# A change to a kernel

A Trainium2 kernel in Tile. Each change is traced through the code before it is run; then its result is given, and at the end why.

## The inputs

From the reference program:

~~~python
D_MODEL = 1024
BATCH = 1
SEQ = 512
DEPTH = 2
CHUNK = 64
Q_BLOCK = 128
N_MIXERS = 2
MEM_LEN = 256
MEM_WIDTH = D_MODEL // 4
MEM_HEADS = 4
MEM_HEAD_DIM = MEM_WIDTH // MEM_HEADS
TOKEN_WIDTH = D_MODEL - MEM_WIDTH
MIX_WIDTH = TOKEN_WIDTH + MEM_WIDTH
DIFF_HEAD_DIM = 64
DIFF_HEADS = TOKEN_WIDTH // (2 * DIFF_HEAD_DIM)
DIFF_PROJ = 3 * TOKEN_WIDTH + MEM_WIDTH
GLA_HEADS = 4
GLA_V_DIM = TOKEN_WIDTH // GLA_HEADS
GLA_K_DIM = GLA_V_DIM // 2
GLA_GATE_RANK = 16
GLA_GATE_TAU = 16.0
GLA_PROJ = 2 * GLA_HEADS * GLA_K_DIM + 2 * TOKEN_WIDTH + GLA_GATE_RANK + MEM_WIDTH
REL_BUCKETS = 32
REL_MAX_DIST = 128
D_FF = ((8 * D_MODEL // 3 + 127) // 128) * 128
CONV_WIDTH = 3
EPS = 1e-6
N_DIFF_LAYERS = (DEPTH + N_MIXERS - 1) // N_MIXERS
N_GLA_LAYERS = DEPTH // N_MIXERS
kernel_name = 'hybrid_diffattn_gla_memxattn_convffn'
_drawn_inputs = setup_inputs
def setup_inputs(seed: int = 0) -> dict:
    key = jax.random.key(seed)
    ks = jax.random.split(key, 21)
    f32 = jnp.float32
    def nrm(k, shape, scale):
        return jax.random.normal(k, shape, f32) * scale
    def gain(k, shape):
        return 1.0 + 0.05 * jax.random.normal(k, shape, f32)
    return {
        'x': nrm(ks[0], (BATCH, SEQ, D_MODEL), 1.0),
        'mem': nrm(ks[1], (BATCH, MEM_LEN, D_MODEL), 1.0),
        'rel_bias': nrm(ks[2], (REL_BUCKETS, DIFF_HEADS), 0.5),
        'attn_norm': gain(ks[3], (DEPTH, D_MODEL)),
        'ffn_norm': gain(ks[4], (DEPTH, D_MODEL)),
        'mem_norm': gain(ks[5], (DEPTH, D_MODEL)),
        'w_in_diff': nrm(ks[6], (N_DIFF_LAYERS, D_MODEL, DIFF_PROJ), D_MODEL ** -0.5),
        'diff_qk_norm': gain(ks[7], (N_DIFF_LAYERS, 2, DIFF_HEAD_DIM)),
        'diff_lambda': nrm(ks[8], (N_DIFF_LAYERS, 4, DIFF_HEAD_DIM), 0.1),
        'diff_out_norm': gain(ks[9], (N_DIFF_LAYERS, 2 * DIFF_HEAD_DIM)),
        'w_in_gla': nrm(ks[10], (N_GLA_LAYERS, D_MODEL, GLA_PROJ), D_MODEL ** -0.5),
        'gla_gate_w': nrm(ks[11], (N_GLA_LAYERS, GLA_GATE_RANK, GLA_HEADS * GLA_K_DIM), GLA_GATE_RANK ** -0.5),
        'gla_gate_b': nrm(ks[12], (N_GLA_LAYERS, GLA_HEADS * GLA_K_DIM), 0.1),
        'gla_out_norm': gain(ks[13], (N_GLA_LAYERS, GLA_V_DIM)),
        'w_mem_kv': nrm(ks[14], (DEPTH, D_MODEL, 2 * MEM_WIDTH), D_MODEL ** -0.5),
        'mem_qk_norm': gain(ks[15], (DEPTH, 2, MEM_HEAD_DIM)),
        'w_out': nrm(ks[16], (DEPTH, MIX_WIDTH, D_MODEL), MIX_WIDTH ** -0.5),
        'w_up': nrm(ks[17], (DEPTH, D_MODEL, 2 * D_FF), D_MODEL ** -0.5),
        'conv_w': nrm(ks[18], (DEPTH, CONV_WIDTH, 2 * D_FF), CONV_WIDTH ** -0.5),
        'conv_b': nrm(ks[19], (DEPTH, 2 * D_FF), 0.02),
        'w_down': nrm(ks[20], (DEPTH, D_FF, D_MODEL), D_FF ** -0.5),
    }
def setup_inputs(seed=0):
    import zlib
    import numpy as np
    out = dict(_drawn_inputs(seed))
    spreads = {}
    factors = {'mem_norm': 8.0,
     'gla_gate_b': 3.493,
     'gla_out_norm': 12.316,
     'mem_qk_norm': 8.0,
     'conv_b': 2.956}
    for name, (base, spread) in spreads.items():
        noise = np.random.default_rng([zlib.crc32(name.encode()), seed]).standard_normal(out[name].shape)
        drawn = base * np.exp(spread * noise) if base else spread * noise
        out[name] = __import__('jax').numpy.asarray(drawn.astype(out[name].dtype))
    for name, factor in factors.items():
        out[name] = (out[name] * factor).astype(out[name].dtype)
    return out
~~~

## The kernel

This version passes the check below. Parts that the changes do not touch are left out, as marked.

~~~python
import math
from bisect import bisect
from collections import deque
from contextlib import ExitStack
from itertools import cycle
import concourse.bass as bass
import concourse.tile as tile
from concourse import mybir
from concourse._compat import with_exitstack
F32 = mybir.dt.float32
F32R = mybir.dt.float32r
I32 = mybir.dt.int32
AF = mybir.ActivationFunctionType
ALU = mybir.AluOpType
AX = mybir.AxisListType
PSUM = bass.MemoryType.PSUM
DRAM = bass.MemoryType.DRAM
D = 1024
S = 512
KT = D // 128
NB = S // 128
MEM = 256
DFF = 2816
NJ = 2 * DFF // 128
EPS = 1e-6
LAM_INIT = 0.8 - 0.6 * math.exp(-0.3 * 0)
WTILE = 1024
GROUPS = (3, 4, 4)
XS = 36
WB = 5
RAWS = 6
DOWN = ((0, "a11"), (0, "s1"), (0, "a12"), (0, "s2"), (0, "s4"), (0, "s3"), (1, "a11"), (0, "a22"),
        (1, "s1"), (1, "s2"), (1, "a12"), (1, "s3"), (1, "s4"), (1, "a22"))
STEPS, FILL = (8, 14, 20, 26), (3.2, 2.5, 1.2, 0.8, 1.3)
K8 = tuple(range(KT))
C4 = tuple(range(4))
PASS = ([[(c, (0, 1, 2)) for c in C4], [(c, (3, 6, 7, 4, 5)) for c in C4]],
        [[(c, (0, 1, 2, 6, 7)) for c in (0, 1, 2)] + [(3, (0, 1, 2))],
         [(c, (3, 4, 5)) for c in (0, 1, 2)] + [(3, (6, 7, 3, 4, 5))]])
def _ffn():
    steps, q = [], 0
    for i, nq in enumerate(GROUPS):
        steps += [("up", t) for t in range(2 * q + (i > 0), 2 * (q + nq) + (i + 1 < len(GROUPS)))]
        steps.append(("down", i))
        q += nq
    return steps
def _pieces():
    plan = []
    def piece(key, name, i, ks, *ranges):
        plan.append((key, name, i, ks, ranges))
# ... lines 51 to 92 left out
    def __init__(self):
        self.q = deque()
        self.credit = 0.0
    def add(self, cost, fn):
        self.q.append((cost, fn))
    def mark(self, name):
        self.q.append((0.0, name))
    def _pop(self):
        cost, fn = self.q.popleft()
        if isinstance(fn, str):
            return fn
        fn()
        self.credit -= cost
        return None
    def fill(self, us):
        self.credit = min(self.credit, 0.0) + us
        while self.q and (self.credit > 0 or isinstance(self.q[0][1], str)):
            self._pop()
    def need(self, name):
        if any(fn == name for _, fn in self.q):
            credit = self.credit
            while self._pop() != name:
                pass
            self.credit = credit
    def flush(self):
        while self.q:
            self._pop()
        self.credit = 0.0
@with_exitstack
def trunk(ctx, tc, head_d, x_t, mem_t, wpack, cols_a_d, cols_d, conv_d, gate_d, rel_bias, diff_lambda, consts, onehot, out):
    nc = tc.nc
    mm = nc.tensor.matmul
    V, A, G = nc.vector, nc.scalar, nc.gpsimd
    perm = ctx.enter_context(tc.tile_pool(name="perm", bufs=1))
    xs = ctx.enter_context(tc.tile_pool(name="xs", bufs=1))
    wp = ctx.enter_context(tc.tile_pool(name="wp", bufs=2))
    cp = ctx.enter_context(tc.tile_pool(name="cp", bufs=4))
    ps = ctx.enter_context(tc.tile_pool(name="ps", bufs=2, space=PSUM))
    dr = ctx.enter_context(tc.tile_pool(name="dr", bufs=1, space=DRAM))
    ctx.enter_context(tc.manual_schedule(engines={mybir.EngineType.PE}))
    def bank(tag):
        return ps.tile([128, 512], F32, name=f"ps_{tag}", tag=tag)
    def xtile():
        return xs.tile([128, S], F32, name="xt", tag="xs", bufs=XS)
    def split_tiles(pool=None, tag="xs", bufs=XS):
        pool = pool or xs
        return (pool.tile([128, S], F32R, name=tag + "h", tag=tag, bufs=bufs),
                pool.tile([128, S], F32R, name=tag + "l", tag=tag, bufs=bufs))
    def small(name, bufs=None):
        return cp.tile([128, 16], F32, name=name, tag=name, bufs=bufs)
    def blk(b, w=128):
        return slice(w * b, w * b + w)
    C = perm.tile([128, 768], F32, name="C")
    ident, U, BEU = C[:, 0:128], C[:, 128:256], C[:, 256:384]
    MP, MF = C[:, 384:512].bitcast(I32), C[:, 512:640].bitcast(I32)
    ones = C[:, 640:768]
    eps = perm.tile([128, 1], F32, name="eps")
    V.memset(eps, EPS)
    def transpose(dst, src):
        n = src.shape[0]
        nc.tensor.transpose(dst, src, ident[:n, :n])
    def tables(name):
        tc.keep_in_program_order(A.preload_act_table_set(name))
    def newton(v, y, t):
        V.tensor_mul(t, y, y)
        V.scalar_tensor_tensor(t, t, -0.5, v, op0=ALU.mult, op1=ALU.mult)
        V.scalar_tensor_tensor(y, t, 1.5, y, op0=ALU.add, op1=ALU.mult)
    def rsqrt(src, n, inv, on_dve=False, y=None):
        v, t = small("rs_v")[:, :n], small("rs_t")[:, :n]
        y = small("rs_y")[:, :n] if y is None else y
        V.tensor_scalar(v, src, inv, EPS, op0=ALU.mult, op1=ALU.add)
# ... lines 164 to 174 left out
    at = [0]
    def split_weights(c, raw, hi, lo, pin=False):
        ins = A.copy(hi[:, c], raw[:, c])
        if pin:
            tc.keep_in_program_order(ins)
        V.tensor_sub(lo[:, c], raw[:, c], hi[:, c].bitcast(F32))
    def raw_tile():
        return wp.tile([128, WTILE], F32, name="raw", tag="raw", bufs=RAWS)
    def load_raw(raw, n):
        nc.sync.dma_start(raw[:, :n], wpack[at[0], :, :n])
        at[0] += 1
        return raw
    wsums = {}
    def make_sum(key, todo):
        n, name = 256 * GROUPS[key[2]], key[4]
        r = wsums.setdefault(key[:4], {})
        v = lambda t: r[t][:, :n]
        if name == "a11":
            for t in ("a11", "s3", "a22", "a12"):
                r[t] = load_raw(raw_tile(), n)
            r["s1"], r["s2"] = raw_tile(), raw_tile()
            G.tensor_add(v("s1"), v("s3"), v("a22"))
            G.tensor_sub(v("s2"), v("s1"), v("a11"))
            G.tensor_sub(v("s3"), v("a11"), v("s3"))
        if name == "s4":
            r["s4"] = r["a12"]
            G.tensor_sub(v("s4"), v("s4"), v("s2"))
        hi, lo = (wp.tile([128, WTILE], F32R, name=t, tag=t, bufs=WB) for t in ("whi", "wlo"))
        split_weights(slice(0, n), r[name], hi, lo)
        return hi, lo
    def make_piece(raws=None, between=None):
        key = plan[len(made)][0]
        if key[0] == "d":
            made.append(make_sum(key, blocks[len(made)]))
            return
        parts = []
        for i, (_, _, kk, _, w) in enumerate(blocks[len(made)]):
            n = len(kk)
            raw = load_raw(raw_tile(), n * w) if raws is None else raws[i]
            hi, lo = (wp.tile([128, WTILE], F32R, name=t, tag=t, bufs=WB) for t in ("whi", "wlo"))
            if between is not None and i == 3:
                between()
            split_weights(slice(0, n * w), raw, hi, lo, len(made) == 2)
# ... lines 218 to 220 left out
    def prefetch(i):
        size = lambda j: 1 if plan[j][0][0] == "d" else len(blocks[j])
        by_block = plan[i][0][0] in "ud"
        while len(made) <= i or (len(made) < len(plan) and (
                sum(map(size, range(i, len(made) + 1))) <= WB if by_block else len(made) < i + 2)):
            make_piece()
    def weights(key, more=True):
        i = used[0]
        assert plan[i][0] == key, (plan[i][0], key)
        if more:
            prefetch(i)
        used[0] += 1
        parts, made[i] = made[i], None
        return parts
    def split(hi, lo, src, gain):
        A.activation(hi, src, AF.Copy, scale=gain)
        V.scalar_tensor_tensor(lo, src, gain, hi.bitcast(F32), op0=ALU.mult, op1=ALU.subtract)
    F = Filler()
    def gemm(sh, sl, nb, key, w, evac, hook=None):
# ... lines 240 to 255 left out
        for b in range(nb):
            for k in range(0, KT, 2):
                F.add(6 * w / 2370.0, lambda b=b, k=k: unit(b, k, k + 2))
    def product(p, parts, n, pairs, ids=None):
        ids = range(len(parts)) if ids is None else ids
        first, last = (ids[0], ids[-1]) if len(ids) == len(parts) else (0, len(parts) - 1)
        for i in ids:
            (hi, lo), (bh, bl) = parts[i], pairs[i]
            mm(p, hi[:, blk(n)], bh, start=i == first, stop=False)
            mm(p, hi[:, blk(n)], bl, start=False, stop=False)
            mm(p, lo[:, blk(n)], bh, start=False, stop=i == last)
    xT = [None] * KT
    xh, xl = [None] * KT, [None] * KT
    xres = dr.tile([KT, 128, S], F32, name="xres")
    bias_d = dr.tile([6, 640], F32, name="bias_d")
    cols_a = perm.tile([128, 32], F32, name="cols_a")
    cols = perm.tile([128, 26], F32, name="cols")
    cv = [perm.tile([128, 4, NJ], F32, name=f"cv{l}") for l in range(2)]
    gw = perm.tile([96, 384], F32, name="gw")
    nlam = perm.tile([128, 1], F32, name="nlam")
    kmT = [perm.tile([128, 2, MEM], F32, name=f"kmT{l}") for l in range(2)]
    vm = [perm.tile([128, 2, MEM], F32, name=f"vm{l}") for l in range(2)]
    r_x = perm.tile([128, 3, 4], F32, name="r_x")
    r_mem = perm.tile([128, 2], F32, name="r_mem")
    def col(i, t=cols):
        return t[:, i:i + 1]
# ... lines 282 to 289 left out
    def group_norm(pool, y, nb, ng, d, on_dve=False):
        ss = small("ss")
        for b in range(0, nb, 2):
            sq = xtile()[:, :2 * ng * d]
            A.activation(sq, y[:, b:b + 2].rearrange("p b n -> p (b n)"), AF.Square)
            V.reduce_sum(ss[:, b * ng:(b + 2) * ng], sq.rearrange("p (g d) -> p g d", d=d), axis=AX.X)
        r = rsqrt(ss[:, :nb * ng], nb * ng, 1.0 / d, on_dve)
        yv = y.rearrange("p b (g d) -> p (b g) d", d=d)
        V.tensor_mul(yv, yv, r.unsqueeze(2).to_broadcast([128, nb * ng, d]))
    def bias_rows(rb, oh, bs):
        for c in (slice(0, 512), slice(512, 640)):
            n = c.stop - c.start
            p = bank("lg")
            mm(p[:6, :n], rb, oh[:, c], start=True, stop=True)
            V.tensor_copy(bs[c.start // 512], p[:6, :n])
    def lam(lv, lp):
        l2 = small("l2")[:, :2]
        lv4 = lv.rearrange("p (a c b) -> p a c b", a=2, c=2)
        V.tensor_mul(lp, lv4[:, :, 0], lv4[:, :, 1])
        V.reduce_sum(l2, lp, axis=AX.X)
        A.activation(l2, l2, AF.Exp)
        V.scalar_tensor_tensor(nlam, l2[:, 1:2], -LAM_INIT, l2[:, 0:1], op0=ALU.add, op1=ALU.subtract)
    tables("natural_log_exp_and_others")
    memT = [xtile() for _ in range(4)]
    first = [bank("mm"), bank("mm"), bank("sm"), bank("sm")]
    def squares(src, acc):
        sq = xtile()
        A.activation(sq, src, AF.Square)
        if acc[0] is not None:
            V.tensor_add(sq, sq, acc[0])
        acc[0] = sq
    def token_rsqrt(tag, sq, nb, y, on_dve=False):
        p = bank(tag)
        for b in range(nb):
            mm(p[:, b:b + 1], sq[:, blk(b)], ones[:, 0:1], start=True, stop=True)
        return rsqrt(p[:, :nb], nb, 1.0 / D, on_dve, y=y)
    def small_vectors():
        for c in (c_dq, c_mq(0), c_mq(1)):
            V.tensor_scalar_mul(c, c, 0.125)
        V.tensor_scalar_mul(c_do, c_do, 1.0 - LAM_INIT)
        for t in range(3):
            V.tensor_scalar_mul(c_go(t), c_go(t), 0.5)
        lam(lv, xtile()[:, 0:128].rearrange("p (a b) -> p a b", a=2))
    E = mybir.EngineType
    load = nc.sync.dma_start
    with tc.tile_pool(name="ini", bufs=1) as ip, tc.manual_schedule(engines={E.Activation, E.DVE, E.Pool, E.SP}):
        idle = ip.tile([128, 512], F32, name="idle")
        rb = ip.tile([32, 6], F32, name="rb")
        oh = ip.tile([32, 640], F32, name="oh")
        bs = xtile()[:6], xtile()[:6, :128]
        lv = xtile()[:, :256]
        G.memset(idle, 0.0)
        p = bank("tp")
        for n in (512, 320):
            mm(p[:, :n], idle[:, 0:128], idle[:, :n], start=True, stop=True)
        raws = [ip.tile([128, WTILE], F32, name=f"raw{i}") for i in range(4)]
        A.dma_start(raws[0][:, blk(0, S)], wpack[0, :, blk(0, S)])
        head = ip.tile([128, 32 + S], F32, name="head")
        for c in (slice(0, 32 + S // 2), slice(32 + S // 2, 32 + S)):
            load(head[:, c], head_d[:, c])
        xT[0] = head[:, 32:]
        for k in range(1, KT):
            xT[k] = xtile()
            load(xT[k], x_t[k])
            load(raws[k // 2][:, blk(k % 2, S)], wpack[k // 2, :, blk(k % 2, S)])
        load(cols_a, cols_a_d)
        at[0] = 4
        load(C[:, 640:768], consts[:, 640:768])
        load(rb, rel_bias)
        load(oh, onehot)
        second = [load_raw(raw_tile(), WTILE) for _ in range(3)]
        load(cols, cols_d)
        load(lv, diff_lambda[0].rearrange("a b -> (a b)").partition_broadcast(128))
        parts, acc, split_w = [], [None], [None]
        made.append(parts)
        def operands(k):
            if k % 2 == 0:
                split_w[0] = [wp.tile([128, WTILE], F32R, name=n, tag=n, bufs=WB) for n in ("whi", "wlo")]
# ... lines 368 to 409 left out
    def mem_squares():
        for i in range(4):
            squares(memT[i], mem_acc)
        sq = mem_acc[0]
        V.tensor_add(sq[:, 0:256], sq[:, 0:256], sq[:, 256:512])
    def mem_kv(l):
        hs, ls = [None] * KT, [None] * KT
        km = [None]
        def operands():
            if l == 0:
                mem_squares()
            km[0] = xtile().rearrange("p (b n) -> p b n", b=2)
            for k in range(KT):
                if k % 2 == 0:
                    mh, ml = split_tiles()
                c = blk(k % 2, 256)
                hs[k], ls[k] = mh[:, c], ml[:, c]
                split(hs[k], ls[k], memT[k // 2][:, c], c_mem(l, k))
        def ev(b, p):
            A.activation(km[0][:, b], p[:, :256], AF.Copy, scale=r_mem[:, b:b + 1])
            A.activation(vm[l][:, b], p[:, 256:], AF.Copy, scale=r_mem[:, b:b + 1])
        def keys():
            F.need(f"kv{l}")
            p = bank("lg")
            for hp in range(2):
                for b in range(2):
                    transpose(p[:, 256 * hp + 128 * b:256 * hp + 128 * b + 128], km[0][:, b, blk(hp)])
            A.activation(kmT[l].rearrange("p a b -> p (a b)"), p, AF.Copy, scale=c_mk(l))
        gemm(hs, ls, 2, ("kv", l), 512, ev,
             (lambda: token_rsqrt("lg", mem_acc[0], 2, r_mem)) if l == 0 else None)
        F.add(0.0, lambda: group_norm(None, km[0], 2, 4, 64))
        F.mark(f"kv{l}")
        return operands, keys
    class MemAttn:
        def __init__(self, pool, l, qm, mix, on_dve):
            self.pool, self.l, self.qm, self.mix, self.on_dve = pool, l, qm, mix, on_dve
            self.live = {}
        def norm(self):
            group_norm(self.pool, self.qm, NB, 4, 64, self.on_dve)
        def queries(self):
            self.qT = [xtile() for _ in range(2)]
            for hp in range(2):
                p = bank("tp")
                for b in range(NB):
                    transpose(p[:, blk(b)], self.qm[:, b, blk(hp)])
                A.activation(self.qT[hp], p, AF.Copy, scale=c_mq(self.l))
        def logits(self, b):
            sm, rc = small("smm")[:, :4], small("rcm")[:, :4]
            pl = bank("lg"), bank("lg")
            for hp in range(2):
                for j in range(2):
                    hh = blk(j, 64)
                    mm(pl[j][:, blk(hp, 256)], self.qT[hp][hh, blk(b)], kmT[self.l][hh, hp], start=True, stop=True)
            for j in range(2):
                nm = small("nmm")
                V.tensor_reduce(nm[:, :2], pl[j].rearrange("p (a b) -> p a b", a=2), axis=AX.X, op=ALU.max,
                                negate=True)
                pe = xtile()
                for hp in range(2):
                    A.activation(pe[:, blk(hp, 256)], pl[j][:, blk(hp, 256)], AF.Exp, bias=nm[:, hp:hp + 1],
                                 accum_out=sm[:, 2 * j + hp:2 * j + hp + 1])
                V.reciprocal(rc[:, blk(j, 2)], sm[:, blk(j, 2)])
                pv = pe.rearrange("p (a b) -> p a b", a=2)
                V.tensor_mul(pv, pv, rc[:, blk(j, 2)].unsqueeze(2).to_broadcast([128, 2, 256]))
                self.live[2 * b + j] = pe
        def turn(self, u):
            pe = self.live[u]
            pt = bank("tp")
            for t in range(4):
                transpose(pt[:, blk(t)], pe[:, blk(t)])
            pT = xtile()
            (V.tensor_copy if self.l or u % 2 == 0 else A.copy)(pT, pt)
            self.live[u] = pT
        def values(self, b):
            if b == 0:
                for hp in range(2):
                    self.mix[6 + hp] = split_tiles() if self.l else split_tiles(self.pool, "mx", 4)
            pT = self.live.pop(2 * b), self.live.pop(2 * b + 1)
            po = bank("sm" if self.l else "tp")
            for hp in range(2):
                for kb in range(2):
                    for j in range(2):
                        mm(po[blk(j, 64), blk(hp)], vm[self.l][:, kb, blk(2 * hp + j, 64)],
                           pT[j][:, blk(2 * hp + kb)], start=kb == 0, stop=kb == 1)
            for hp in range(2):
                mh, ml = self.mix[6 + hp]
                split(mh[:, blk(b)], ml[:, blk(b)], po[:, blk(hp)], 1.0)
    def diff_layer(pool, mix, acc):
        r = r_x[:, 0]
        qm = pool.tile([128, NB, MEM], F32, name="qm", bufs=1)
        v0 = pool.tile([128, NB, 256], F32, name="v0", bufs=1)
        v12 = pool.tile([128, NB, 512], F32, name="v12", bufs=1)
        vs = [v0, v12[:, :, 0:256], v12[:, :, 256:512]]
        qk = {}
        def halves(d0, d1):
            def ev(b, p):
                A.activation(d0[:, b], p[:, :256], AF.Copy, scale=r[:, b:b + 1])
                A.activation(d1[:, b], p[:, 256:], AF.Copy, scale=r[:, b:b + 1])
            return ev
        def project_qk(pr):
            qk[pr] = (pool.tile([128, NB, 256], F32, name="qs", bufs=1),
                      pool.tile([128, NB, 256], F32, name="ks", bufs=1))
            gemm(xh, xl, NB, ("qk", pr), 512, halves(*qk[pr]))
            F.mark(f"qk{pr}")
        heads = {}
        def norms(pr, i):
            F.need(f"qk{pr}")
            group_norm(pool, qk[pr][i], NB, 4, 64)
        def prepare(h):
            pr, j = divmod(h, 2)
            t2 = []
            for src, g, nm in zip(qk[pr], (c_dq, c_dk), ("qT", "kT")):
                dst = pool.tile([128, S], F32, name=nm, bufs=3)
# ... lines 523 to 527 left out
            sm = cp.tile([128, 16], F32, name="smd", tag="smd")
            heads[h] = dict(q=t2[0], k=t2[1], s2=sm.rearrange("p (m b) -> p m b", b=8),
                            nm=small("nmd"), rc=small("rcd"), v=vs[pr], j=j)
        live = {}
        def logits(u):
            h, i = divmod(u, 4)
            H = heads[h]
            nk = 128 * (i + 1)
            s2, nm, rc = H["s2"], H["nm"], H["rc"]
            if i == 0:
                bt = H["bt"] = pool.tile([128, S], F32, name="bt", bufs=2)
                src = bass.AP(tensor=bias_d.tensor, offset=bias_d[h].offset + 1, ap=[[1, 128], [1, 512]])
                nc.sync.dma_start(bt, src)
                G.memset(bt[0:64, 0:64], -1e30)
            e = []
            pls = bank("lg"), bank("lg")
            cuts = (0, nk) if i == 0 else (0, nk // 2, nk)
            for k0, k1 in zip(cuts, cuts[1:]):
                for m in range(2):
                    hh = blk(m, 64)
                    mm(pls[m][:, k0:k1], H["q"][hh, blk(i)], H["k"][hh, k0:k1], start=True, stop=True)
            for m in range(2):
                pl = pls[m]
                em = xtile()
                n1 = nm[:, 2 * i + m:2 * i + m + 1]
                V.tensor_tensor_reduce(
                    out=em[:, :nk], in0=pl[:, :nk], in1=H["bt"][:, 127 + 128 * i::-1], scale=-1.0,
                    scalar=1e38, op0=ALU.add, op1=ALU.min, accum_out=n1)
                A.activation(em[:, :nk], em[:, :nk], AF.Exp, scale=-1.0, bias=n1,
                             accum_out=s2[:, m, i:i + 1])
                e.append(em)
            V.reciprocal(rc[:, 2 * i:2 * i + 1], s2[:, 1, i:i + 1])
            V.tensor_scalar(rc[:, 2 * i + 1:2 * i + 2], rc[:, 2 * i:2 * i + 1],
                            s2[:, 0, i:i + 1], nlam, op0=ALU.mult, op1=ALU.mult)
            V.scalar_tensor_tensor(e[1][:, :nk], e[1][:, :nk], rc[:, 2 * i + 1:2 * i + 2],
                                   e[0][:, :nk], op0=ALU.mult, op1=ALU.add)
            live[u] = e[1]
        def turn(u):
            i = u % 4
            nk = 128 * (i + 1)
            pt = bank("tp")
            for kb in range(i + 1):
                transpose(pt[:, blk(kb)], live[u][:, blk(kb)])
            wT = xtile()
            A.copy(wT[:, :nk], pt[:, :nk])
            live[u] = wT
        def values(u):
            h, i = divmod(u, 4)
            H = heads[h]
            if i == 0:
                F.need(f"v{h // 2}")
                H["po"] = bank("sm")
            po, wT = H["po"], live.pop(u)
            for kb in range(i + 1):
                mm(po[:, blk(i)], wT[:, blk(kb)], H["v"][:, kb, blk(H["j"])], start=kb == 0, stop=kb == i)
            if i == 3:
                rs, ss, sq = small("rs0")[:, :NB], small("ss")[:, :NB], xtile()
                V.reciprocal(rs, H["s2"][:, 0, :NB])
                for b in range(NB):
                    A.activation(sq[:, blk(b)], po[:, blk(b)], AF.Square, scale=rs[:, b:b + 1],
                                 accum_out=ss[:, b:b + 1])
                V.tensor_mul(rs, rs, rsqrt(ss, NB, 1.0 / 128))
                o = H["o"] = pool.tile([128, NB, 128], F32, name="o", bufs=2)
                V.tensor_mul(o, po.rearrange("p (b d) -> p b d", d=128),
                             rs.unsqueeze(2).to_broadcast([128, NB, 128]))
        def finish(h):
            p = bank("tp")
            for b in range(NB):
                transpose(p[:, blk(b)], heads[h]["o"][:, b])
            mh, ml = split_tiles()
            split(mh, ml, p, c_do)
            mix[h] = (mh, ml)
        qk[0] = (pool.tile([128, NB, 256], F32, name="qs", bufs=1),
                 pool.tile([128, NB, 256], F32, name="ks", bufs=1))
# ... lines 602 to 665 left out
    def gla_layer(pool, mix, acc):
        r = r_x[:, 2]
        qm = pool.tile([128, NB, MEM], F32, name="qm", bufs=1)
        q = pool.tile([128, NB, 384], F32, name="q", bufs=1)
        k = pool.tile([128, NB, 384], F32, name="k", bufs=1)
        v = pool.tile([128, NB, 768], F32, name="gv", bufs=1)
        rr = pool.tile([128, NB, 768], F32, name="rr", bufs=1)
        gl = pool.tile([128, NB, 16], F32, name="gl", bufs=1)
# ... lines 674 to 676 left out
        def scales():
            token_rsqrt("sm", acc[0], NB, r_x[:, 2], True)
            V.tensor_scalar_mul(rq[:, :NB], r, 96.0 ** -0.5)
            V.tensor_scalar_mul(rh[:, :NB], r, 0.5)
        def copy(dst, src, b, sc=r):
            A.activation(dst, src, AF.Copy, scale=sc[:, b:b + 1])
        def ev_gl(b, p):
            copy(gl[:, b], p[:, :16], b)
            copy(qm[:, b], p[:, 16:], b)
        def ev_r(b, p, off, w):
            th = xtile()[:, :w]
            d = rr[:, b, off:off + w]
            A.activation(th, p, AF.Tanh, scale=rh[:, b:b + 1])
            copy(d, p, b)
            V.scalar_tensor_tensor(d, th, 1.0, d, op0=ALU.add, op1=ALU.mult)
        def ev0(b, p):
            copy(q[:, b], p[:, :384], b, rq)
            copy(k[:, b, :128], p[:, 384:], b)
        def ev1(b, p):
            copy(k[:, b, 128:], p[:, :256], b)
            copy(v[:, b, :256], p[:, 256:], b)
# ... lines 698 to 725 left out
        sums = []
        for h in range(4):
# ... lines 728 to 734 left out
            sums.append(pool.tile([96, S], F32, name=f"gs{h}", bufs=1))
# ... lines 736 to 744 left out
                ma.turn(2 * t - 1)
            if t > 1:
                ma.values(t - 2)
            if t < 4:
                ma.logits(t)
            F.fill(4.0)
        egs = [xtile()[:96] for _ in range(2)]
        ie, ed, qi, ke, ki = (xtile()[:96] for _ in range(5))
        s = xtile()
        G.memset(s, 0.0)
        sv = s.rearrange("p (b n) -> p b n", b=NB)
        kd, o_, qx, e2 = {}, {}, {}, {}
        def decays(h):
            g, eg = sums[h], egs[h % 2]
            ends = small("hb")[:96, :8].rearrange("p (b c) -> p b c", b=NB)
            e2[h] = small("e2")[:96, :NB]
            g4 = g.rearrange("p (b c n) -> p b c n", b=NB, c=2)
            V.tensor_copy(ends[:, :, 1:2], g4[:, :, 1, 63:64])
            V.tensor_add(ends[:, :, 0:1], g4[:, :, 0, 63:64], g4[:, :, 1, 63:64])
            V.tensor_sub(ed.rearrange("p (c n) -> p c n", n=64),
                         ends.rearrange("p b c -> p (b c)").unsqueeze(2).to_broadcast([96, 8, 64]),
                         g.rearrange("p (c n) -> p c n", n=64))
            A.activation(eg, g, AF.Exp, scale=1.0 / 16)
# ... lines 768 to 770 left out
        def products(h):
# ... lines 772 to 778 left out
            x = qx[h] = pool.tile([96, NB, 192], F32, name="qx", bufs=2)
# ... lines 780 to 786 left out
        def scores(h):
            pp = bank("lg")
            for b in range(NB):
                mm(pp[:, blk(b)], ke[:, blk(b)], qi[:, blk(b)], start=True, stop=True)
            V.copy_predicated(sv, MF.unsqueeze(1).to_broadcast([128, NB, 128]),
                              pp.rearrange("p (b n) -> p b n", b=NB))
        def past_scores(h, b2):
            pp = bank("lg")
            for b in (2 * b2, 2 * b2 + 1):
                mm(pp[:, blk(b % 2, 192)], ki[:, blk(b)], qx[h][:, b], start=True, stop=True)
            pv = pp[:, :384].rearrange("p (b c n) -> p b c n", b=2, c=3)
            V.copy_predicated(
                sv[:, 2 * b2:2 * b2 + 2].rearrange("p b (c n) -> p b c n", c=2),
                MP.rearrange("p (c n) -> p c n", c=2).unsqueeze(1).to_broadcast([128, 2, 2, 64]), pv[:, :, 0:3:2])
            A.copy(sv[0:64, 2 * b2:2 * b2 + 2, 64:128], pv[0:64, :, 1])
        def turn_keys(h):
            pt = bank("tp")
            for b in range(3):
                transpose(pt[:, blk(b, 96)], ed[:, blk(b)])
            kd[h] = pool.tile([128, 3, 96], F32, name="kd", bufs=1)
            A.copy(kd[h].rearrange("p b d -> p (b d)"), pt[:, :288])
        state = {}
        def states(h, b2):
# ... lines 810 to 815 left out
            for b in bs:
                sl = p[:96, blk(b % 2, 192)]
                sn = pool.tile([96, 192], F32, name="st", bufs=4)
# ... lines 819 to 823 left out
        def outputs(h, b2):
            hv = blk(h, 192)
            if b2 == 0:
                o_[h] = pool.tile([128, NB, 192], F32, name="go", bufs=2)
            po = bank("sm")
            for b in (2 * b2, 2 * b2 + 1):
                oc = blk(b % 2, 192)
                mm(po[:, oc], s[:, blk(b)], v[:, b, hv], start=True, stop=b == 0)
                if b:
                    mm(po[:, oc], qx[h][:, b, 0:128], state[b - 1], start=False, stop=True)
            A.copy(o_[h][:, 2 * b2:2 * b2 + 2].rearrange("p b d -> p (b d)"), po[:, :384])
        def gate(pair):
            F.need(f"r{pair}")
            for h in (2 * pair, 2 * pair + 1):
                V.tensor_mul(rr[:, :, blk(h, 192)], rr[:, :, blk(h, 192)], o_[h])
        def finish(pair):
            for t in range(3 * pair, 3 * pair + 3):
                p = bank("tp")
                for b in range(NB):
                    transpose(p[:, blk(b)], rr[:, b, blk(t)])
                mh, ml = split_tiles()
                split(mh, ml, p, c_go(t % 3))
                mix[t] = (mh, ml)
                F.fill(1.2)
# ... lines 848 to 877 left out
        gate(1)
        F.fill(8.0)
        finish(1)
        F.flush()
    def load_x(src):
        for k in range(KT):
            xT[k] = xtile()
            nc.sync.dma_start(xT[k], src[k])
    def update(n, p, gain, acc):
        V.tensor_add(xT[n], xT[n], p)
        if gain is not None:
            settle(n, gain, acc)
    def settle(n, gain, acc):
        xh[n], xl[n] = split_tiles()
        split(xh[n], xl[n], xT[n], gain(n))
        squares(xT[n], acc)
    def out_proj(l, mix, part, acc, late=None):
        got, kk = {}, dict(PASS[l][part])
        turns = cycle(("mm", "mm", "sm", "sm") if late is not None else ("mm", "sm") if acc else ("mm",))
        def unit(n, i):
            c, ks = n // 2, kk[n // 2]
            if i == 0:
                if c not in got:
                    got[c] = weights(("o", l, part, c))
                got["p", n] = bank(next(turns))
            p = got["p", n]
            product(p, got[c], n % 2, [mix[k] for k in ks], (i,))
            if i == len(ks) - 1:
                update(n, p, None if acc is None else (lambda k: c_ffn(l, k)), acc)
        def give(units):
            for u in units:
                F.add(0.65, lambda u=u: unit(*u))
        units = [(2 * c + n, i) for c, ks in PASS[l][part] for n in range(2) for i in range(len(ks))]
        if late is None:
            return give(units)
        early = [u for u in units if u[0] < 4 and kk[u[0] // 2][u[1]] != late]
        give([u for u in early if u[0] < 3])
        return lambda: give([u for u in early if u[0] == 3] + [u for u in units if u not in early])
    def ffn(pool, l, acc):
        rB = pool.tile([128, S], F32, name="rB", bufs=1)
        us = pool.tile([128, 4 * (S + 32)], F32, name="us", bufs=1)
        us = [us[:, blk(i, S + 32)][:, :S + 2] for i in range(4)]
        for u in us:
            G.memset(u[:, 0:2], 0.0)
        nu = [0]
        def up(parts):
            i = nu[0]
            nu[0] += 1
            p = bank("mm" if i % 4 < 2 else "sm")
            product(p, parts, 0, list(zip(xh, xl)))
            return p, us[i % 4]
        def conv(p, u, j):
            V.tensor_mul(u[:, 2:], p, rB)
            c = pool.tile([128, S], F32, name="cvo", bufs=6)
            A.activation(c, u[:, 2:], AF.Identity, scale=cv[l][:, 2, j:j + 1], bias=cv[l][:, 3, j:j + 1])
            V.scalar_tensor_tensor(c, u[:, 1:S + 1], cv[l][:, 1, j:j + 1], c, op0=ALU.mult, op1=ALU.add)
            V.scalar_tensor_tensor(c, u[:, 0:S], cv[l][:, 0, j:j + 1], c, op0=ALU.mult, op1=ALU.add)
            return c
        def row_scales(sq):
            p = bank("tp")
            mm(p, ones, sq, start=True, stop=True)
            v, t = xtile(), xtile()
            A.activation(rB, p, AF.Ln, scale=1.0 / D, bias=eps)
            V.tensor_scalar(v, p, 1.0 / D, EPS, op0=ALU.mult, op1=ALU.add)
            A.activation(rB, rB, AF.Exp, scale=-0.5)
            newton(v, rB, t)
        def middle(n, m, op, prev):
            lo, hi = m[:, blk(0, 256)], m[:, blk(1, 256)]
            def put(dst, src):
                A.copy(dst[:, :, 0:256], src)
                V.tensor_sub(dst[:, :, 256:512], src, dst[:, :, 0:256].bitcast(F32))
            one = lambda t: t.rearrange("p (a b) -> p a b", a=1)
            if n == 0:
                t = pool.tile([128, 4, 256], F32, name="mt", bufs=1)
                b11, t1 = (xs.tile([128, S], F32R, name=x, tag="xs", bufs=XS) for x in ("b11", "t1"))
                G.tensor_sub(t[:, 0], hi, lo)
                put(one(b11), one(lo))
                put(one(t1), t[:, 0:1])
                op.update(b11=b11, t1=t1)
                return t, hi
            t, hi0 = prev
            G.tensor_sub(t[:, 1], hi, t[:, 0])
            G.tensor_sub(t[:, 2], hi, hi0)
            G.tensor_sub(t[:, 3], lo, t[:, 1])
            r = pool.tile([128, 5, S], F32R, name="mid", bufs=max(GROUPS))
            put(r[:, 0:2], m.rearrange("p (a b) -> p a b", a=2))
            put(r[:, 2:5], t[:, 1:4])
            op.update(zip(("b21", "b22", "t2", "t3", "t4"), (r[:, i] for i in range(5))))
        def down(g, mids, finish):
            last, ks = len(mids) - 1, tuple(range(len(mids)))
            parts, banks, first = {}, {}, used[0]
            def step(c, tag, w, m, ks=ks, start=False, more=True):
                if (c, w) not in parts:
                    parts[c, w] = weights(("d", l, g, c, w), more)
                elif more:
                    prefetch(first + more)
                if start:
                    banks[c, tag] = bank(tag)
                p = banks[c, tag]
                hi, lo = parts[c, w]
                for k in ks:
                    mv = mids[k][m]
                    for n in range(2):
                        o, ws = p[:, blk(n, 256)], slice(256 * k + 128 * n, 256 * k + 128 * n + 128)
                        terms = (hi, mv[:, 0:256]), (hi, mv[:, 256:512]), (lo, mv[:, 0:256])
                        for i, (a, b) in enumerate(terms):
                            mm(o, a[:, ws], b, start=start and (k, n, i) == (0, 0, 0), stop=k == last and i == 2,
                               skip_group_check=True)
            def add(c, tag, f, t):
                for n in range(2):
                    x = xT[4 * c + 2 * f + n][:, blk(t, 256)]
                    V.tensor_add(x, x, banks[c, tag][:, blk(n, 256)])
            def done(c, f):
                for n in range(2):
                    finish(4 * c + 2 * f + n)
            if g + 1 < len(GROUPS):
                step(0, "lg", "a11", "b11", start=True)
                add(0, "lg", 0, 0)
                step(0, "tp", "s1", "t1", start=True)
                add(0, "tp", 1, 1)
                step(0, "mm", "a12", "b21", start=True)
                add(0, "mm", 0, 0)
            else:
                step(0, "lg", "a11", "b11", ks[:-1], True)
                step(0, "tp", "s1", "t1", ks[:-1], True, False)
                step(0, "mm", "a12", "b21", ks[:-1], True, False)
                step(0, "lg", "a11", "b11", ks[-1:], more=False)
# ... lines 1005 to 1022 left out
            add(1, "tp", 1, 1)
            step(1, "lg", "s2", "t2")
            add(1, "lg", 0, 1)
            step(1, "mm", "a12", "b21", start=True)
            add(1, "mm", 0, 0)
            step(1, "lg", "s3", "t3")
            add(1, "lg", 1, 1)
            step(1, "tp", "s4", "b22")
            add(1, "tp", 0, 1)
            done(1, 0)
            step(1, "lg", "a22", "t4")
            add(1, "lg", 1, 0)
            done(1, 1)
        acc2, mids, live = [None], [], []
        def finish(n):
            if l == 0:
                settle(n, lambda k: c_attn(1, k), acc2)
                nc.sync.dma_start(xres[n], xT[n])
            else:
                nc.sync.dma_start(out[n], xT[n])
        for what, i in _ffn():
            if what == "up":
                ua = up(weights(("u", l, i, 0)))
                if i == 0:
                    row_scales(acc[0])
                ug = up(weights(("u", l, i, 1)))
                ca = conv(*ua, i)
                cg = conv(*ug, 22 + i)
                A.activation(cg, cg, AF.Silu)
                V.tensor_mul(ca, ca, cg)
                if i % 2 == 0:
                    live = [{}, None]
                    mids.append(live[0])
                live[1] = middle(i % 2, ca, *live)
            else:
                n, last = GROUPS[i], i == len(GROUPS) - 1
                if last and l == 0:
                    tables("natural_log_exp_and_others")
                with tc.manual_schedule(engines={E.Activation, E.DVE, E.Pool}):
                    down(i, mids[:n], finish if last else lambda n: None)
                mids = mids[n:]
        return acc2
    acc = None
    for l in range(2):
        with tc.tile_pool(name=f"at{l}", bufs=2) as pool:
            mix = [None] * 8
            sums, acc = acc, [None]
            if l == 0:
                diff_layer(pool, mix, acc)
# ... lines 1072 to 1075 left out
        with tc.tile_pool(name=f"ff{l}", bufs=2) as pool:
# ... lines 1077 to 1080 left out
    same = (i[:, None] // 64) == (i[None, :] // 64)
# ... lines 1082 to 1095 left out
def kernel(**inputs):
# ... lines 1097 to 1104 left out
    def wide(a, n):
        return a.reshape(n, 128).T
# ... lines 1107 to 1113 left out
    two = lambda a: np.concatenate([a, a], axis=-1).reshape(-1, 128).T
# ... lines 1115 to 1132 left out
    for name, a in layouts.items():
        a = np.ascontiguousarray(a)
        arrays[f"in_{name}_dram"] = a
        args.append(nc.dram_tensor(f"in_{name}_dram", a.shape, mybir.dt.from_np(a.dtype),
                                   kind="ExternalInput").ap())
    args.append(nc.dram_tensor("out_0_dram", (KT, 128, S), F32, kind="ExternalOutput").ap())
# ... lines 1139 to 1143 left out
~~~

## The check

Each version is built for the chip and then run in the instruction-level simulator with its race detector on. The run must end, and the outputs must be finite and agree with the reference within bounds. A version can fail by a data race, a semaphore race, a deadlock, NaN or inf, wrong values, a read of memory that it has not written, or a refusal by the build. The simulator fills memory that was never written with NaN and refuses most reads of bytes that still belong to an earlier tile. Tile gives a tile its slot at its first write; tiles of one tag take their slots in the order in which the code first writes them, while other ready work may be reordered; a deadlock over slots is found when the kernel is built. The race detector takes semaphore waits and drains, with what follows from them, as order. Queue order serves between TensorE's matmuls and transposes, except in the row-tile case below; on another engine it does not order a compute instruction's write after an earlier compute instruction's read, whatever the distance. It also counts as data races, when nothing orders them, two engines on one PSUM bank and 32-partition quadrant, reads included; two matmuls from different row tiles of one tiling mode into one bank and quadrant; and two Pool instructions in which different Q7 cores both read or both write the same 16 partitions, the cores being counted from each operand's start partition. A wait on an engine's compute instruction covers its earlier compute instructions. Most reads of SBUF or PSUM bytes last written under another tensor's name are refused, padding included.

## Change 1, to the kernel above

~~~diff
--- before.py
+++ after.py
@@ -26,8 +26,8 @@
 LAM_INIT = 0.8 - 0.6 * math.exp(-0.3 * 0)
 WTILE = 1024
 GROUPS = (3, 4, 4)
-XS = 36
-WB = 5
+XS = 29
+WB = 4
 RAWS = 6
 DOWN = ((0, "a11"), (0, "s1"), (0, "a12"), (0, "s2"), (0, "s4"), (0, "s3"), (1, "a11"), (0, "a22"),
         (1, "s1"), (1, "s2"), (1, "a12"), (1, "s3"), (1, "s4"), (1, "a22"))
@@ -192,13 +192,17 @@
         if name == "a11":
             for t in ("a11", "s3", "a22", "a12"):
                 r[t] = load_raw(raw_tile(), n)
-            r["s1"], r["s2"] = raw_tile(), raw_tile()
-            G.tensor_add(v("s1"), v("s3"), v("a22"))
-            G.tensor_sub(v("s2"), v("s1"), v("a11"))
-            G.tensor_sub(v("s3"), v("a11"), v("s3"))
+        if name == "s1":
+            r["s1"] = raw_tile()
+            V.tensor_add(v("s1"), v("s3"), v("a22"))
+        if name == "s2":
+            r["s2"] = r["s1"]
+            V.tensor_sub(v("s2"), v("s2"), v("a11"))
+        if name == "s3":
+            V.tensor_sub(v("s3"), v("a11"), v("s3"))
         if name == "s4":
             r["s4"] = r["a12"]
-            G.tensor_sub(v("s4"), v("s4"), v("s2"))
+            V.tensor_sub(v("s4"), v("s4"), v("s2"))
         hi, lo = (wp.tile([128, WTILE], F32R, name=t, tag=t, bufs=WB) for t in ("whi", "wlo"))
         split_weights(slice(0, n), r[name], hi, lo)
         return hi, lo
@@ -264,7 +268,7 @@
             mm(p, hi[:, blk(n)], bh, start=i == first, stop=False)
             mm(p, hi[:, blk(n)], bl, start=False, stop=False)
             mm(p, lo[:, blk(n)], bh, start=False, stop=i == last)
-    xT = [None] * KT
+    xT, xpair = [None] * KT, [None] * (KT // 2)
     xh, xl = [None] * KT, [None] * KT
     xres = dr.tile([KT, 128, S], F32, name="xres")
     bias_d = dr.tile([6, 640], F32, name="bias_d")
@@ -881,7 +885,9 @@
         F.flush()
     def load_x(src):
         for k in range(KT):
-            xT[k] = xtile()
+            if k % 2 == 0:
+                xpair[k // 2] = xs.tile([128, 2, S], F32, name="xp", tag="xp", bufs=KT // 2)
+            xT[k] = xpair[k // 2][:, k % 2]
             nc.sync.dma_start(xT[k], src[k])
     def update(n, p, gain, acc):
         V.tensor_add(xT[n], xT[n], p)
@@ -928,7 +934,7 @@
             return p, us[i % 4]
         def conv(p, u, j):
             V.tensor_mul(u[:, 2:], p, rB)
-            c = pool.tile([128, S], F32, name="cvo", bufs=6)
+            c = pool.tile([128, S], F32, name="cvo", bufs=4)
             A.activation(c, u[:, 2:], AF.Identity, scale=cv[l][:, 2, j:j + 1], bias=cv[l][:, 3, j:j + 1])
             V.scalar_tensor_tensor(c, u[:, 1:S + 1], cv[l][:, 1, j:j + 1], c, op0=ALU.mult, op1=ALU.add)
             V.scalar_tensor_tensor(c, u[:, 0:S], cv[l][:, 0, j:j + 1], c, op0=ALU.mult, op1=ALU.add)
@@ -941,28 +947,23 @@
             V.tensor_scalar(v, p, 1.0 / D, EPS, op0=ALU.mult, op1=ALU.add)
             A.activation(rB, rB, AF.Exp, scale=-0.5)
             newton(v, rB, t)
-        def middle(n, m, op, prev):
-            lo, hi = m[:, blk(0, 256)], m[:, blk(1, 256)]
-            def put(dst, src):
-                A.copy(dst[:, :, 0:256], src)
-                V.tensor_sub(dst[:, :, 256:512], src, dst[:, :, 0:256].bitcast(F32))
-            one = lambda t: t.rearrange("p (a b) -> p a b", a=1)
+        def middle(n, w, op):
+            def put(names, src, hi, lo, make=None):
+                A.copy(hi, src)
+                if make is not None:
+                    make()
+                V.tensor_sub(lo, src, hi.bitcast(F32))
+                op.update((t, (hi[:, i], lo[:, i])) for i, t in enumerate(names))
             if n == 0:
-                t = pool.tile([128, 4, 256], F32, name="mt", bufs=1)
-                b11, t1 = (xs.tile([128, S], F32R, name=x, tag="xs", bufs=XS) for x in ("b11", "t1"))
-                G.tensor_sub(t[:, 0], hi, lo)
-                put(one(b11), one(lo))
-                put(one(t1), t[:, 0:1])
-                op.update(b11=b11, t1=t1)
-                return t, hi
-            t, hi0 = prev
-            G.tensor_sub(t[:, 1], hi, t[:, 0])
-            G.tensor_sub(t[:, 2], hi, hi0)
-            G.tensor_sub(t[:, 3], lo, t[:, 1])
-            r = pool.tile([128, 5, S], F32R, name="mid", bufs=max(GROUPS))
-            put(r[:, 0:2], m.rearrange("p (a b) -> p a b", a=2))
-            put(r[:, 2:5], t[:, 1:4])
-            op.update(zip(("b21", "b22", "t2", "t3", "t4"), (r[:, i] for i in range(5))))
+                V.tensor_sub(w[:, 0], w[:, 2], w[:, 1])
+                put(("t1", "b11"), w[:, 0:2], *(t.rearrange("p (a b) -> p a b", a=2) for t in split_tiles()))
+                return
+            hi, lo = (pool.tile([128, 5, 256], F32R, name=t, bufs=max(GROUPS)) for t in ("midh", "midl"))
+            def sums():
+                V.tensor_sub(w[:, 5:7], w[:, 4:5].to_broadcast([128, 2, 256]), w[:, 0:3:2])
+                V.tensor_sub(w[:, 7], w[:, 3], w[:, 5])
+            put(("b21", "b22"), w[:, 3:5], hi[:, 0:2], lo[:, 0:2], sums)
+            put(("t2", "t3", "t4"), w[:, 5:8], hi[:, 2:5], lo[:, 2:5])
         def down(g, mids, finish):
             last, ks = len(mids) - 1, tuple(range(len(mids)))
             parts, banks, first = {}, {}, used[0]
@@ -976,17 +977,16 @@
                 p = banks[c, tag]
                 hi, lo = parts[c, w]
                 for k in ks:
-                    mv = mids[k][m]
+                    mh, ml = mids[k][m]
                     for n in range(2):
                         o, ws = p[:, blk(n, 256)], slice(256 * k + 128 * n, 256 * k + 128 * n + 128)
-                        terms = (hi, mv[:, 0:256]), (hi, mv[:, 256:512]), (lo, mv[:, 0:256])
+                        terms = (hi, mh), (hi, ml), (lo, mh)
                         for i, (a, b) in enumerate(terms):
                             mm(o, a[:, ws], b, start=start and (k, n, i) == (0, 0, 0), stop=k == last and i == 2,
                                skip_group_check=True)
             def add(c, tag, f, t):
-                for n in range(2):
-                    x = xT[4 * c + 2 * f + n][:, blk(t, 256)]
-                    V.tensor_add(x, x, banks[c, tag][:, blk(n, 256)])
+                x = xpair[2 * c + f][:, :, blk(t, 256)]
+                V.tensor_add(x, x, banks[c, tag].rearrange("p (n s) -> p n s", n=2))
             def done(c, f):
                 for n in range(2):
                     finish(4 * c + 2 * f + n)
@@ -1033,7 +1033,7 @@
             step(1, "lg", "a22", "t4")
             add(1, "lg", 1, 0)
             done(1, 1)
-        acc2, mids, live = [None], [], []
+        acc2, mids = [None], []
         def finish(n):
             if l == 0:
                 settle(n, lambda k: c_attn(1, k), acc2)
@@ -1049,11 +1049,11 @@
                 ca = conv(*ua, i)
                 cg = conv(*ug, 22 + i)
                 A.activation(cg, cg, AF.Silu)
-                V.tensor_mul(ca, ca, cg)
                 if i % 2 == 0:
-                    live = [{}, None]
-                    mids.append(live[0])
-                live[1] = middle(i % 2, ca, *live)
+                    w = pool.tile([128, 8, 256], F32, name="w", bufs=1)
+                    mids.append({})
+                V.tensor_mul(w[:, 1 + 2 * (i % 2):3 + 2 * (i % 2)].rearrange("p a b -> p (a b)"), ca, cg)
+                middle(i % 2, w, mids[-1])
             else:
                 n, last = GROUPS[i], i == len(GROUPS) - 1
                 if last and l == 0:
~~~

### Trace

1. Hunks, in diff order.
 - `XS = 29`, `WB = 4`: slots of tag "xs" (2 KiB each) and of "whi"/"wlo" (4 KiB each).
 - `make_sum`: s1, s2, s3 and s4 move from Pool to DVE and are made lazily; s2 takes over s1's raw tile.
 - `xpair`, `load_x`: xT becomes halves of four [128, 2, 512] tiles, tag "xp".
 - `cvo` goes from 6 to 4 slots.
 - `middle`: one `w` [128, 8, 256], a hi/lo pair in "xs", and `midh`/`midl` in place of `mid`.
 - `step`: takes (mh, ml). `add`: one DVE add per bank.
 - The up branch writes its product into `w` and drops `live`.

2. Do the lazy sums still give the old values? For c=0, DOWN runs a11, s1, a12, s2, s4, s3, a22.
 - s1 = s3 + a22, from raw data that nothing has changed yet.
 - s2 = s1 − a11 in place. The s1 operand was already split when s1 was made.
 - s4 = a12 − s2 into a12's tile, after (0,"a12") was split.
 - s3 = a11 − s3. Raw s3 was last needed by s1, and a11 is never overwritten.
 For c=1 the order a11, s1, s2, a12, s3, s4, a22 keeps the same relations. The values match.

3. In-place s2 overwrites bytes that `A.copy(hi[:, c], raw[:, c])` and DVE's `V.tensor_sub(lo...)` read for s1. Is that write ordered? All go through one tile object, so Tile's access history sees both readers and emits the waits. The RAW between s1 and s2 on DVE is tracked the same way. Each operand starts at partition 0, so no two-quadrant hazard arises. With Pool gone from here, no Q7 core ordering is at issue.

4. Raw slots, RAWS = 6. A key now takes 5 tiles: a11, s3, a22, a12, s1. (1,a11) is made before (0,a22), so four loads arrive while c=0's a22 is live. They need four slots, and c=0's a22 holds only one of the six. c=0's other tiles have their last uses in the s4 and s3 pieces or earlier, so no load waits for the split of (0,a22). The split of (0,a22) is emitted right after and needs only its own raw data and a whi/wlo slot. The c=1 a11 split needs only the first load. The waits close no cycle. The `at[0]` load order is unchanged.

5. WB = 4 in `down`. `prefetch(i)` stops when pieces i to len(made) exceed 4. At the first step a11, s1, a12, s2 are the pieces within that limit: four slots exactly. In the last group a11, s1 and a12 are held over `ks[:-1]`, s1 and a12 with `more=False`. No new split is emitted before a11's last use unless an unseen line does so (1005 to 1022 left out). Inside `down` ACT and DVE are in program order, so a fifth split emitted before a11's last matmul would have its slot release hang on a later matmul. `step(0, "lg", "a11", "b11", ks[-1:], more=False)` comes first in the printed lines.

6. WB = 4 for projection pieces. With width 512, eight k-slices of two per 1024 columns make 4 tiles, which fits. The next piece's four splits wait for the current piece's last block. With five slots three of the four waited for those same last-block matmuls, so the extra wait adds only the last k pair. The pinned copies of piece 2 (`len(made) == 2`) meet the same kind of wait as before. The exact emission inside `operands` and `gemm` is left out.

7. XS = 29: FFN demand. xh/xl hold 16. A down group holds up to 4 pairs plus one early even half, `2 * (q + nq) + (i + 1 < len(GROUPS))`, so 5 × 2 = 10 tiles. Total 26. At the start, the acc square and `v, t` come with only a few mids. In the last down of layer 0 the old xh is done; 16 new, 8 mids and about 2 squares also make 26. xT is no longer in this tag.

8. XS in `out_proj`. Layer 0 part 1 uses mixes 3, 4, 5 from "xs" (6 tiles; 6 and 7 are in "mx"), with up to 16 xh/xl and 2 squares: 24. Layer 1 part 1 uses mixes 3 to 7: 10 + 14 + 2 = 26 before the last settle. Both fit.

9. XS in the attention phases. memT takes 4, xh/xl 16, and `mem_kv` operands 8, so 28 if all live together, plus one square. `km` is first written at evacuation, after the hook for l = 0. `logits` also needs two `em`. If the kv operands were written while xh was still needed and attention was under way, 29 would be short. The order is set by left-out lines (602 to 665, `_pieces`). Formerly `load_x` took 8 of 36, leaving 28 beside a loaded x; the new 29 exceeds that. Phases before `load_x` do lose slots, so this stays the open risk.

10. `middle`, n = 0 at i = 0: the product fills w[1:3], so lo is at 1 and hi at 2. w[0] = w2 − w1 = hi − lo, the old t1. `put(("t1", "b11"), w[:, 0:2])` maps index 0 to t1 and 1 to b11.
 n = 1 at i = 1: w[3:5] = b21, b22. w[5] = w4 − w0 and w[6] = w4 − w2, since `w[:, 0:3:2]` picks 0 and 2. w[7] = w3 − w5. The old t[1], t[2], t[3] were hi − t0, hi − hi0, lo − t1: equal.
 Each row is written under `w` before its read. At i = 6, w[0:3] survive `down(0)`, and i = 7 fills 3 to 7. i = 8 opens a new `w`, which waits for the old one's readers. `ca`/`cg` need two cvo slots per trip.

11. `midh`/`midl` have 4 slots, groups at most 4. The early half of the next pair allocates none, so `down` runs before a fifth is written. Matmul terms are (hi, mh), (hi, ml), (lo, mh), with [128, 256] slices as before.

12. `add`: pair 2c+f, half n is k = 4c+2f+n, matching `xT[k] = xpair[k // 2][:, k % 2]`. The bank viewed as (n s) has n at 256·n, matching `blk(n, 256)`. One PSUM and one SBUF input is legal for DVE. Both halves are written by the step before. `finish` sees the same xT slices. The second `load_x` reuses xp slots after their last reads and store.

13. Space per partition: XS −14336, xp +16384, WB −8192, so −6144 bytes. In the FFN pool cvo −4096, w +4096, mid pair 40960 as before. Total use falls.

14. The index algebra, initialisation and printed waits all close. What remains is slot starvation in "xs" before `load_x`, or an unseen line needing a fifth weight tile; either would be a build-time deadlock. The riskiest new access is the in-place s2 over s1, closed by the s1 split being issued in the earlier `make_sum` call on the same tile. The forecast is a pass, with deadlock as the alternative.

Verdict before the run: it passes the check (chance of passing: 73 in 100).

### Result

The version deadlocked.

~~~text
DeadlockException: Deadlock detected!
Tile bt_1263 (needed by I-1264, InstDMACopy from kernel.py::544) is waiting for a slot of tag 'bt' (without tag= or offset=, a tile's tag is its name) of pool 'at0' (bufs=2); all of that tag's slots are held by bt_570, bt_863.
Tile whi_650 (needed by I-652, InstTensorCopy from kernel.py::177) is waiting for a slot of tag 'whi' (without tag= or offset=, a tile's tag is its name) of pool 'wp' (bufs=4); all of that tag's slots are held by whi_449, whi_455, whi_461, whi_467.
Tile raw_921 (needed by I-922, InstDMACopy from kernel.py::184) is waiting for a slot of tag 'raw' (without tag= or offset=, a tile's tag is its name) of pool 'wp' (bufs=6); all of that tag's slots are held by raw_648, raw_654, raw_660, raw_666, raw_909, raw_915.
Tile xt_733 (needed by I-734, InstActivation from kernel.py::298) is waiting for a slot of tag 'xs' of pool 'xs' (bufs=29); all of that tag's slots are held by xsh_158, xsh_168, xsh_192, xsh_213, xsh_236, xsh_257, xsh_286, xsh_307, xsh_708, xsh_714, xsh_720, xsh_726, xsl_159, xsl_169, xsl_193, xsl_214, xsl_237, xsl_258, xsl_287, xsl_308, xsl_709, xsl_715, xsl_721, xsl_727, xt_703, xt_92, xt_93, xt_94, xt_95.
Tile ps_lg_806 (needed by I-808, InstMatmult from kernel.py::552) is waiting for a slot of tag 'lg' of pool 'ps' (bufs=2); all of that tag's slots are held by ps_lg_749, ps_lg_750.
If the tiles on a line above must be live at the same time, raise bufs= for their tag or give some of them another tag.
  line 1139, in kernel: with _tile.TileContext(nc) as tc:
~~~

## Why change 1 failed

Another version passed the same check. Against the failing version (the hunks that bear on the fault; 8 others are left out):

~~~diff
--- before.py
+++ after.py
@@ -26,8 +26,8 @@
 LAM_INIT = 0.8 - 0.6 * math.exp(-0.3 * 0)
 WTILE = 1024
 GROUPS = (3, 4, 4)
-XS = 29
-WB = 4
+X2, XS, EM = 16, 5, 7
+WB = 5
 RAWS = 6
 DOWN = ((0, "a11"), (0, "s1"), (0, "a12"), (0, "s2"), (0, "s4"), (0, "s3"), (1, "a11"), (0, "a22"),
         (1, "s1"), (1, "s2"), (1, "a12"), (1, "s3"), (1, "s4"), (1, "a22"))
@@ -134,8 +134,12 @@
         return ps.tile([128, 512], F32, name=f"ps_{tag}", tag=tag)
     def xtile():
         return xs.tile([128, S], F32, name="xt", tag="xs", bufs=XS)
-    def split_tiles(pool=None, tag="xs", bufs=XS):
-        pool = pool or xs
+    def pair(dt=F32):
+        t = xs.tile([128, 2, S], dt, name="x2", tag="x2", bufs=X2)
+        return t[:, 0], t[:, 1]
+    def split_tiles(pool=None, tag=None, bufs=None):
+        if pool is None:
+            return pair(F32R)
         return (pool.tile([128, S], F32R, name=tag + "h", tag=tag, bufs=bufs),
                 pool.tile([128, S], F32R, name=tag + "l", tag=tag, bufs=bufs))
     def small(name, bufs=None):
@@ -314,7 +318,7 @@
         A.activation(l2, l2, AF.Exp)
         V.scalar_tensor_tensor(nlam, l2[:, 1:2], -LAM_INIT, l2[:, 0:1], op0=ALU.add, op1=ALU.subtract)
     tables("natural_log_exp_and_others")
-    memT = [xtile() for _ in range(4)]
+    memT = [*pair(), *pair()]
     first = [bank("mm"), bank("mm"), bank("sm"), bank("sm")]
     def squares(src, acc):
         sq = xtile()
@@ -552,7 +561,7 @@
                     mm(pls[m][:, k0:k1], H["q"][hh, blk(i)], H["k"][hh, k0:k1], start=True, stop=True)
             for m in range(2):
                 pl = pls[m]
-                em = xtile()
+                em = pool.tile([128, S], F32, name="em", bufs=EM)
                 n1 = nm[:, 2 * i + m:2 * i + m + 1]
                 V.tensor_tensor_reduce(
                     out=em[:, :nk], in0=pl[:, :nk], in1=H["bt"][:, 127 + 128 * i::-1], scale=-1.0,
@@ -572,7 +581,7 @@
             pt = bank("tp")
             for kb in range(i + 1):
                 transpose(pt[:, blk(kb)], live[u][:, blk(kb)])
-            wT = xtile()
+            wT = pool.tile([128, S], F32, name="em", bufs=EM)
             A.copy(wT[:, :nk], pt[:, :nk])
             live[u] = wT
         def values(u):
~~~

`XS = 29` leaves tag "xs" no spare slot in layer 0's attention. The message lists all 29 holders: 16 `xsh`/`xsl` with low numbers (xh and xl), four `xt_92` to `xt_95` (`memT`), eight for `mem_kv`'s operands (`xsh_708` to `xsl_727`), and `xt_703`, by its number the summed memory square.

The waiter, `xt_733`, is the `sq = xtile()` in `group_norm`. Tiles of one tag are first written in code order, so later `em = xtile()` tiles queue behind it.

The rest of the circle is likely this. Bank tiles `ps_lg_749` and `ps_lg_750` hold logits whose first reader writes an `em`. So I-808, the next `logits` matmul, gets no bank. PE is under `manual_schedule`, so the memory gemm's matmuls behind I-808 never run, and they would free the operands and `xt_703`.

`whi_650` also waits, all four "whi" slots being held. Whether `WB = 4` closes a circle of its own is not run separately.

The repair is a real cure. `pair` and `X2 = 16` put xh/xl, memT and the operands in their own tag (8 + 2 + 4 = 14 tiles), `em` with `EM = 7` holds the logits' temporaries, and five "xs" slots remain for squares and the like. `WB` returns to 5. The deciding rule, slots granted per tag in code order, is the check's; the counts come from the message.

On a chip. The build stops while the instructions are being ordered, so no program exists and nothing reaches a chip.

The trace in hindsight. Step 9 reached the right place and left it unresolved. It counted "28 if all live together, plus one square", which is 29, exactly `XS`. It then noted that `logits` "also needs two `em`", and called it an "open risk".

It left open whether the attention work overlaps those holders. The printed code points to an overlap: `mem_kv` puts its gemm on the filler `F`, whose units run between attention steps, and `memT` is read again for the second layer. `group_norm`'s `sq`, `em` and `wT` all drew on the same tag, behind the same 29.

Its comparison with "28 beside a loaded x" also misled. `load_x` comes after this phase, so moving xT to "xp" gave these tiles nothing back, while the cut from 36 took seven slots.

Step 14 then named slot starvation in "xs" as what remained, yet forecast a pass over a count with no slack. Step 6 called the wait for weight slots harmless; the message shows `whi_650` among the stuck tiles, though its share is not separable.

To carry over. When a change moves some tiles out of a shared tag and cuts its `bufs`, count the live tiles in each phase that the moved tiles never occupied. A phase whose long-lived tiles alone fill the tag will deadlock if in-order work that must run before their release needs one more slot.
